# A change to a kernel

A Trainium2 kernel in raw Bass for eight cores. Each change is traced through the code before it is run; then its result is given, and at the end why.

## The inputs

From the reference program:

~~~python
D_MODEL = 1024
BATCH = 8
SEQ = 2048
DEPTH = 1
GRID_W = 64
NA_HEADS = 8
NA_HEAD_DIM = 64
NA_WIN_ROWS = 8
NA_WIN_COLS = 16
DIFF_HEADS = 4
DIFF_QK_DIM = 64
DIFF_V_DIM = 2 * DIFF_QK_DIM
Q_BLOCK = 128
MEM_TOKENS = 256
MEM_HEADS = 4
MEM_HEAD_DIM = 128
D_FF = 2816
N_BRANCH = 3
NORM_EPS = 1e-6
NA_WIDTH = NA_HEADS * NA_HEAD_DIM
DIFF_QK_WIDTH = DIFF_HEADS * 2 * DIFF_QK_DIM
DIFF_V_WIDTH = DIFF_HEADS * DIFF_V_DIM
MEM_WIDTH = MEM_HEADS * MEM_HEAD_DIM
IN_WIDTH = 3 * NA_WIDTH + 2 * DIFF_QK_WIDTH + DIFF_V_WIDTH + MEM_WIDTH
def setup_inputs(seed: int = 0) -> dict:
    key = jax.random.key(seed)
    ks = jax.random.split(key, 32)
    f32 = jnp.float32
    nrm = lambda k, shape, scale: jax.random.normal(k, shape, f32) * scale
    gain = lambda k, shape: 1.0 + 0.05 * jax.random.normal(k, shape, f32)
    L, D = DEPTH, D_MODEL
    return {
        "x": jax.random.normal(ks[0], (BATCH, SEQ, D), f32),
        "mem": jax.random.normal(ks[1], (BATCH, MEM_TOKENS, D), f32),
        "ffn1_norm": gain(ks[2], (L, D)),
        "ffn1_w_gate": nrm(ks[3], (L, D, D_FF), D ** -0.5),
        "ffn1_w_up": nrm(ks[4], (L, D, D_FF), D ** -0.5),
        "ffn1_w_down": nrm(ks[5], (L, D_FF, D), D_FF ** -0.5),
        "mix_norm": gain(ks[6], (L, D)),
        "w_in": nrm(ks[7], (L, D, IN_WIDTH), D ** -0.5),
        "na_rpb": nrm(ks[8], (L, NA_HEADS, 2 * NA_WIN_ROWS - 1, 2 * NA_WIN_COLS - 1), 0.1),
        "diff_lambda_q1": nrm(ks[9], (L, DIFF_QK_DIM), 0.1),
        "diff_lambda_k1": nrm(ks[10], (L, DIFF_QK_DIM), 0.1),
        "diff_lambda_q2": nrm(ks[11], (L, DIFF_QK_DIM), 0.1),
        "diff_lambda_k2": nrm(ks[12], (L, DIFF_QK_DIM), 0.1),
        "diff_subln": gain(ks[13], (L, DIFF_V_DIM)),
        "mem_norm": gain(ks[14], (L, D)),
        "w_mem_kv": nrm(ks[15], (L, D, 2 * MEM_WIDTH), D ** -0.5),
        "w_gate": nrm(ks[16], (L, D, N_BRANCH * D), D ** -0.5),
        "b_gate": nrm(ks[17], (L, N_BRANCH * D), 0.01),
        "w_br_na": nrm(ks[18], (L, NA_WIDTH, D), NA_WIDTH ** -0.5),
        "w_br_diff": nrm(ks[19], (L, DIFF_V_WIDTH, D), DIFF_V_WIDTH ** -0.5),
        "w_br_mem": nrm(ks[20], (L, MEM_WIDTH, D), MEM_WIDTH ** -0.5),
        "w_out": nrm(ks[21], (L, D, D), D ** -0.5),
        "ffn2_norm": gain(ks[22], (L, D)),
        "ffn2_w_gate": nrm(ks[23], (L, D, D_FF), D ** -0.5),
        "ffn2_w_up": nrm(ks[24], (L, D, D_FF), D ** -0.5),
        "ffn2_w_down": nrm(ks[25], (L, D_FF, D), D_FF ** -0.5),
        "final_norm": gain(ks[26], (D,)),
    }
~~~

## The kernel

This version passes the check below. Parts that the changes do not touch are left out, as marked.

~~~python
import contextlib
import numpy as np
import concourse.bass as bass
import concourse.mybir as mybir
from concourse.bass_utils import run_bass_kernel_spmd
F32 = mybir.dt.float32
BF16 = mybir.dt.bfloat16
AF = mybir.ActivationFunctionType
ALU = mybir.AluOpType
S = 2048
D = 1024
NT = 16
KD = 8
# ... lines 14 to 16 left out
LAM_INIT = 0.2
SLOPES = [2.0 ** (-8.0 * (i + 1) / 4) for i in range(4)]
# ... lines 19 to 22 left out
SEMS = (
    ["xa0", "xa1", "xa2", "xa3", "x1", "x2", "x3", "par", "mwq", "ident", "mem", "wkv0", "wkv1", "nab", "wout", "gfin",
     "wsl0", "wsl1", "wm0", "wm1", "out0", "out1", "out2", "out3", "eps", "setup"]
    + [f"n{s}_{k}" for s in (1, 2, 3, 4) for k in ("ss", "ln", "rstd", "hb", "tr", "hT", "ob")]
# ... lines 27 to 37 stand in the diff
        return [(kt, 5 + 4 * t + kt) for kt in range(4)]
    if t >= 14:
        return [(kt, 13 + 4 * (t - 14) + (kt - 12)) for kt in range(12, 16)]
    return [(kt, kt - t + 2) for kt in range(t - 2, t + 3)]
# ... lines 42 to 47 left out
def build_nab(rpb):
    out = np.empty((8, 21, 128, 128), np.float32)
    idx = np.arange(128)
    for v, (t, kt) in enumerate(na_variant_reps()):
        qr = 2 * t + idx // 64
# ... lines 53 to 76 left out
def build_nc():
    nc = bass.Bass("TRN2", target_bir_lowering=False)
    def din(name, shape):
        return nc.dram_tensor(name, list(shape), F32, kind="ExternalInput").ap()
# ... lines 81 to 86 left out
    wgate_d = din("w_gate", [D, 3072])
    wbr_d = [din("w_br_mem", [512, D]), din("w_br_na", [512, D]), din("w_br_diff", [512, D])]
    wout_d = din("w_out", [D, D])
    NPAR = 441
# ... lines 91 to 94 left out
    qaug_d = din("qaug", [2, 4, 512])
    corr_d = din("corr", [128, 4, 128])
# ... lines 97 to 99 left out
    hT = nc.alloc_sbuf_tensor("hT", [128, KD, S], BF16)
    par = nc.alloc_sbuf_tensor("par", [128, NPAR], F32)
    identb = nc.alloc_sbuf_tensor("identb", [128, 128], BF16)
    stat = nc.alloc_sbuf_tensor("stat", [128, 64], F32)
    epsb = nc.alloc_sbuf_tensor("epsb", [128, 1], F32)
    RB = 110592
    R = nc.alloc_sbuf_tensor("R", [128, RB // 4], F32)
    def rv(off, nbytes, dt, pat=None, **kw):
        assert off % 4 == 0 and nbytes % 4 == 0 and off + nbytes <= RB
        v = R[:, off // 4:(off + nbytes) // 4]
        if dt is not F32:
            v = v.bitcast(dt)
        if pat:
            v = v.rearrange(pat, **kw)
        return v
    banks = [nc.alloc_psum_tensor("B%d" % i, [128, 512], F32) for i in range(3)]
    pairs = [nc.alloc_psum_tensor("P%d" % i, [128, 1024], F32) for i in range(2)]
    last_bank = nc.alloc_psum_tensor("B7", [128, 512], F32)
    def bk(i):
        if 3 <= i <= 6:
            return pairs[(i - 3) // 2][:, 512 * ((i - 3) % 2):512 * ((i - 3) % 2) + 512]
        return last_bank[:, :] if i == 7 else banks[i][:, :]
    def bkb(i):
        return bk(i).bitcast(BF16)
    def kpn(w2d):
        return w2d.rearrange("(k p) n -> p k n", p=128)
# ... lines 126 to 129 left out
    sublnc = stat[:, 37:38]
# ... lines 131 to 145 left out
    oT = rv(32768, 16384, BF16, "p (k n) -> p k n", k=4)
    junk_m = rv(86144, 2048, BF16)
    SB = 55296
    qT = rv(SB, 4096, BF16)
    nq = [rv(49152 + i * 8192, 4096, BF16) for i in range(2)]
    nk = [rv(53248 + i * 8192, 4096, BF16) for i in range(2)]
    notok = [rv(65536 + i * 256, 256, BF16) for i in range(8)]
    nw = [rv(67712 + i * 2048, 2048, BF16, "p (k n) -> p k n", k=KD) for i in range(3)]
    nE = [[rv(73856 + i * 2560 + hh * 1280, 1280, BF16) for hh in range(2)] for i in range(2)]
    nv = [rv(80000 + i * 4224, 4160, BF16, "p (t h c) -> p t h c", t=NT, h=2) for i in range(2)]
    nb = [rv(88448 + i * 10752, 10752, BF16) for i in range(2)]
    nbt = [b.rearrange("p (h v q) -> p h v q", h=2, v=21) for b in nb]
    wsl = [[rv(SB + 12416 + s * 6144 + i * 2048, 2048, BF16, "p (k n) -> p k n", k=KD) for i in range(3)]
# ... lines 159 to 168 left out
    wkvs = [rv(off, 8192, BF16, "p (k n) -> p k n", k=KD) for off in (40960, 32768)]
    wmq = [rv(24576 + h * 2048, 2048, BF16, "p (k n) -> p k n", k=KD) for h in range(4)]
    mv = rv(65536, 2112, BF16, "p (t h c) -> p t h c", t=2, h=4)
    mq = [rv(49152 + h * 4096, 4096, BF16) for h in range(4)]
# ... lines 173 to 191 stand in the diff
    with contextlib.ExitStack() as es:
        sm = {n: es.enter_context(nc.semaphore(n)) for n in SEMS}
        block = es.enter_context(nc.Block())
# ... lines 195 to 199 left out
        def inverse_root(e, s, t0, nt, nth):
            e.activation(out=tmps[t0 // 4][:, t0 % 4:t0 % 4 + nt], in_=ss[:, t0:t0 + nt], func=AF.Ln, scale=1.0 / D,
                         bias=epsb[:, 0:1])._wait_ge(sm[f"n{s}_ss"], t0 + nt).then_inc(sm[f"n{s}_ln"], 1)
# ... lines 203 to 248 left out
        def dve_norm_tile(e, s, t, gcol):
            e.tensor_tensor(
# ... lines 251 to 253 left out
                op=ALU.mult)._wait_ge(sm[f"n{s}_tr"], t + 1).then_inc(sm[f"n{s}_hT"], 1)
# ... lines 255 to 263 left out
        def pool_ffn_pair(e, s, wg_d, wu_d, pi):
            sl = pi % 3
            if pi >= 3:
                e.wait_ge(sm[f"f{s}_up"], pair_done(pi - 3))
            e.dma_start(out=wgs[s][sl], in_=kpn(wg_d[:, pi * 256:(pi + 1) * 256])).then_inc(sm[f"f{s}_w{sl}"], 16)
            e.dma_start(out=wus[s][sl], in_=kpn(wu_d[:, pi * 256:(pi + 1) * 256])).then_inc(sm[f"f{s}_w{sl}"], 16)
        def pool_ffn_down(e, s, wd_d, gi):
# ... lines 271 to 274 left out
            elif s == 2:
                e.wait_ge(sm["wo_p"], 32)
# ... lines 277 to 284 left out
        def pe_ffn(e, s):
            for gi, grp in enumerate(GROUPS):
                ncg, c0, u0 = 2 * len(grp), 2 * grp[0], units_before(gi)
                for i, (cl, n) in enumerate(ffn_units(gi)):
                    u = u0 + i
                    pi, cc = grp[cl // 2], cl % 2
                    sl = pi % 3
                    pg, pu = bk(u % 2), bk(2 + u % 2)
                    if n == 0 and cc == 0:
                        e.wait_ge(sm[f"f{s}_w{sl}"], 32 * (pi // 3 + 1))
                    if u == 0 and s == 2:
                        e.wait_ge(sm["wo_x"], 32)
# ... lines 297 to 379 left out
        def act_mem_norm(e, i):
# ... lines 381 to 387 left out
            if i == 2:
                e.activation(out=tmps[0][:, 0:2], in_=ssm, func=AF.Ln, scale=1.0 / D,
                             bias=epsb[:, 0:1])._wait_ge(sm["m_ss"], 2).then_inc(sm["m_ln"], 1)
# ... lines 391 to 425 left out
        def pool_memkv(e):
# ... lines 427 to 429 left out
            for h in range(4):
                c0 = O_MQ + h * 128
                e.dma_start(out=wmq[h], in_=kpn(win_d[:, c0:c0 + 128])).then_inc(sm["mwq"], 16)
            e.wait_ge(sm["f1_up"], pair_done(10))
            e.dma_start(out=wkvs[1], in_=kpn(wkv_d[:, 512:1024])).then_inc(sm["wkv1"], 16)
# ... lines 435 to 462 left out
        def pe_mem(e):
            def project(i):
                h, n = i // 4, i % 4
                for k in range(KD):
                    ins = e.matmul(bk(2 if i in (1, 3) else 7), lhsT=wmq[h][:, k, :], rhs=hT[:, k, n * 512:(n + 1) * 512],
                                   start=(k == 0), stop=(k == KD - 1))
                    if k == 0 and i >= 2:
                        ins._wait_ge(sm["m_q"], i - 1 if i < 4 else i)
                ins.then_inc(sm["m_qp"], 1)
# ... lines 472 to 492 left out
            def turned(i):
                if i:
                    e.wait_ge(sm["m_oT"], i)
                for j in range(4):
                    ins = e.transpose(out=bkb(2)[:, j * 128:(j + 1) * 128], in_=mo[i % 2][:, j, :],
                                      identity=identb[:])
                    if j == 0:
                        ins._wait_ge(sm["m_on"], 2 * i + 2)
                ins.then_inc(sm["m_ot"], 1)
# ... lines 502 to 530 left out
        def dve_mem(e):
            def turned(i):
                e.tensor_copy(out=oT[:, i // 4, (i % 4) * 512:(i % 4 + 1) * 512], in_=bkb(2)[:, 0:512]
                              )._wait_ge(sm["m_ot"], i + 1).then_inc(sm["m_oT"], 1)
            for i in range(16):
# ... lines 536 to 549 left out
                if i:
                    turned(i - 1)
            turned(15)
        def pool_merge(e, b, c):
            sl = c % 2
# ... lines 555 to 569 stand in the diff
                ins.then_inc(sm["g_gp"], 1)
# ... lines 571 to 577 stand in the diff
                ins.then_inc(sm["g_yp"], 1)
            gate(0)
            for i in range(32):
                if i + 1 < 32:
                    gate(i + 1)
                if i == 0:
                    branch_ready()
                output(i)
        def act_merge(e, b):
            for i in range(32):
# ... lines 588 to 590 left out
                e.activation(out=sigs[b][i % 2], in_=bk(3 + i % 3), func=AF.Sigmoid, bias=par[:, bcol:bcol + 1]
                             )._wait_ge(sm["g_gp"], 32 * b + i + 1).then_inc(sm["g_sig"], 1)
        def dve_merge(e, b):
            for i in range(32):
                c, n = i // 4, i % 4
                mslice = mergedT[:, c, n * 512:(n + 1) * 512]
                e.wait_ge(sm["g_yp"], 32 * b + i + 1)
                e.tensor_tensor(out=tts[b][i % 2] if b else mslice, in0=bk(i % 3), in1=sigs[b][i % 2], op=ALU.mult
                                )._wait_ge(sm["g_sig"], 32 * b + i + 1).then_inc(sm["g_y"], 1)
# ... lines 600 to 623 stand in the diff
                e.wait_ge(sm["a_mul"], 32 * (hp - 1))
# ... lines 625 to 669 stand in the diff
                kt0, _, w = window(i)
# ... lines 671 to 677 stand in the diff
                        ins = e.matmul(bk(i % 2)[:, hh * 65:(hh + 1) * 65], lhsT=nE[i % 2][hh][:, c * 128:(c + 1) * 128],
                                       rhs=nv[hp % 2][:, kt0 + c, hh, :], start=(hh == 0 and c == 0), stop=(c == w - 1),
                                       skip_group_check=True)
# ... lines 681 to 708 stand in the diff
                w = window(i)[2]
                for hh in range(2):
                    if hh == 0:
# ... lines 712 to 740 stand in the diff
                if i % 16 == 0 and hh == 0:
                    e.wait_ge(sm["a_bias"], 8 * (hp + 1))
                E = nE[i % 2][hh][:, 0:128 * w]
                e.tensor_tensor(out=E, in0=E, in1=nbt[hp % 2][:, hh, v0:v0 + w, :].rearrange("p v q -> p (v q)"), op=ALU.mult
                                )._wait_ge(sm["a_exp"], 2 * i + hh + 1).then_inc(sm["a_mul"], 1)
            def normed(i):
                o2 = bk(i % 2)[:, 0:130].rearrange("p (h c) -> p h c", h=2)
                rc = stat[:, 44 + 2 * (i % 2):46 + 2 * (i % 2)]
                if i >= 2:
# ... lines 750 to 774 stand in the diff
                    JOB[kind, blk] = nj
                    nj += 1
        JOB["T", 16] = nj
        def load_df_w(e, h):
            li = 8 + h
            if h >= 2:
                e.wait_ge(sm["d_job"], JOB["q", 4 * h - 6] + 1)
            for i, c0 in enumerate((O_DQ, O_DK, O_DV)):
                e.dma_start(out=wsl[li % 2][i], in_=kpn(win_d[:, c0 + h * 128:c0 + (h + 1) * 128])
                            ).then_inc(sm[f"wsl{li % 2}"], 16)
        def load_df_aug(e, h):
            if h >= 2:
# ... lines 787 to 803 stand in the diff
        def pe_df(e):
            def q_mm(bank, blk, k):
                return e.matmul(bank, lhsT=wsl[(blk // 4) % 2][0][:, k, :],
                                rhs=hT[:, k, (blk % 4) * 512:(blk % 4 + 1) * 512], start=(k == 0), stop=(k == KD - 1))
            def k_mm(bank, h, n, k):
                return e.matmul(bank, lhsT=wsl[h % 2][1][:, k, :], rhs=hT[:, k, n * 512:(n + 1) * 512],
                                start=(k == 0), stop=(k == KD - 1))
            def v_mm(bank, h, g, tt, k):
# ... lines 812 to 836 stand in the diff
                if kt == 0:
                    e.wait_ge(sm["d_qr"], blk + 1)
                    if n == 0:
                        e.wait_ge(sm[f"d_aug{h % 2}"], 32 * (h // 2 + 1))
# ... lines 841 to 847 stand in the diff
                    ql, qr = dq[blk % 2][m]
                    if kt // 4 != n:
                        ins = e.matmul(ps, lhsT=kk, rhs=ql if kt // 4 < n else qr, start=True, stop=True)
                    else:
                        c = 128 * jj
                        if jj:
                            e.matmul(ps[:, 0:c], lhsT=kk, rhs=qr[:, 0:c], start=True, stop=True)
                        e.matmul(ps[:, c:512], lhsT=kk, rhs=ql[:, c:512], start=True, stop=False)
                        ins = e.matmul(ps[:, c:c + 128], lhsT=identb[:], rhs=corr[:, h, :], start=False, stop=True)
                ins.then_inc(sm["d_s"], 1)
            def values(U):
# ... lines 859 to 865 stand in the diff
                for a in range(8):
                    j, m = a // 2, a % 2
                    ins = e.matmul(banks[a // 3][:, (a % 3) * 129:(a % 3) * 129 + 129],
                                   lhsT=dE[U % 3][:, m * 512 + j * 128:m * 512 + j * 128 + 128],
                                   rhs=dv[h % 2][:, kt, 0:129], start=(kt == 0 and a % 3 == 0), stop=(kt == NT - 1),
# ... lines 871 to 875 left out
            def job_q(blk, ks):
                for k in ks:
                    ins = q_mm(bk(7), blk + 1, k)
                    if k == 0:
                        ins._wait_ge(sm["d_free"], JOB["q", blk])
                    if k == KD - 1:
                        ins.then_inc(sm["d_job"], 1)
            def job_k(blk, ks):
                for k in ks:
                    ins = k_mm(bk(7), blk // 4 + 1, blk % 4, k)
                    if k == 0:
                        ins._wait_ge(sm["d_free"], JOB["k", blk])
                    if k == KD - 1:
                        ins.then_inc(sm["d_job"], 1)
            def job_v(blk, halves):
                for i in halves:
                    for k in range(4 * (i % 2), 4 * (i % 2) + 4):
                        ins = v_mm(bk(7), blk // 4 + 1, blk % 4, i // 2, k)
                        if i == 0 and k == 0:
                            ins._wait_ge(sm["d_free"], JOB["v", blk])
                if 7 in halves:
                    ins.then_inc(sm["d_job"], 1)
            def job_t(blk):
                e.wait_ge(sm["d_wn"], blk)
                e.wait_ge(sm["d_free"], JOB["T", blk])
                for j in range(4):
                    ins = e.transpose(out=bkb(7)[:, j * 128:(j + 1) * 128], in_=wn[:, j * 128:(j + 1) * 128],
                                      identity=identb[:])
                ins.then_inc(sm["d_job"], 1)
            def jobs(U):
# ... lines 906 to 908 left out
                if blk < 12 and 5 <= kt <= 8:
                    if kt == 5 and blk % 4 == 0:
                        e.wait_ge(sm[f"wsl{(blk // 4 + 1) % 2}"], 48 * ((blk // 4 + 1) // 2 + 1))
                    job_v(blk, [2 * (kt - 5), 2 * (kt - 5) + 1])
                if blk < 12 and 10 <= kt <= 13:
# ... lines 914 to 920 stand in the diff
                e.wait_ge(sm["d_exp"], U + 1)
                if U + 2 < 256:
                    scores(U + 2)
                values(U)
                jobs(U)
            job_t(16)
        def act_df(e):
# ... lines 928 to 932 left out
            for U in range(256):
                blk, kt = U // 16, U % 16
                e.activation(out=dE[U % 3], in_=pairs[U % 2][:, :], func=AF.Exp,
                             bias=-SLOPES[blk // 4] * 512.0 * abs(kt // 4 - blk % 4)
                             )._wait_ge(sm["d_s"], U + 1).then_inc(sm["d_exp"], 1)
# ... lines 938 to 951 stand in the diff
                e.tensor_copy(out=dk[h % 2][0][0:64, c], in_=bank[0:64, :])._wait_ge(sm["d_job"], job + 1)
                e.tensor_copy(out=dk[h % 2][1][64:128, c], in_=bank[64:128, :]).then_inc(sm["d_free"], 1)
            def free_v(bank, h, g, job):
                e.tensor_copy(out=dv[h % 2][:, 4 * g:4 * g + 4, 0:128], in_=bank.rearrange("p (t c) -> p t c", t=4)
                              )._wait_ge(sm["d_job"], job + 1).then_inc(sm["d_free"], 1)
            def free_q(bank, blk, job):
                for m in range(2):
                    r = slice(64 * m, 64 * m + 64)
                    ins = e.tensor_scalar(out=dq[blk % 2][m][0][r, :], in0=bank[r, :], scalar1=0.125, scalar2=None,
                                          op0=ALU.mult)
                    if m == 0:
                        ins._wait_ge(sm["d_job"], job + 1)
                ins.then_inc(sm["d_free"], 1)
                for m in range(2):
                    r = slice(64 * m, 64 * m + 64)
                    ins = e.tensor_copy(out=dq[blk % 2][m][1][r, :], in_=dq[blk % 2][m][0][r, :]
                                        )._wait_ge(sm["d_free"], job + 1)
                ins.then_inc(sm["d_qr"], 1)
# ... lines 970 to 987 left out
            def normed(blk):
                e.tensor_tensor(out=wn.rearrange("p (j c) -> p j c", j=4), in0=dA[:, :, 0, 0:128],
                                in1=drs.unsqueeze(2).to_broadcast([128, 4, 128]), op=ALU.mult
                                )._wait_ge(sm["d_rs"], blk).then_inc(sm["d_wn"], 1)
            def free_t(blk):
# ... lines 993 to 1008 stand in the diff
                if blk < 15:
                    free_q(bk(7), blk + 1, JOB["q", blk])
                if blk < 12:
                    free_v(bk(7), blk // 4 + 1, blk % 4, JOB["v", blk])
# ... lines 1013 to 1029 left out
        def dve_final(e, t):
# ... lines 1031 to 1034 left out
            e.scalar_tensor_tensor(out=outb[t % 4], in0=xs[:, t, :], scalar=rstd[:, t:t + 1], in1=gfin,
                                   op0=ALU.mult, op1=ALU.mult)._wait_ge(sm["n4_rstd"], t + 1).then_inc(sm["n4_ob"], 1)
        def pe_out(e):
            e.wait_ge(sm["wout"], 16)
            for i in range(32):
                t, j = i // 2, i % 2
                if i >= 4:
                    e.wait_ge(sm["wo_x"], i - 3)
                elif i == 0:
                    e.wait_ge(sm["g_sig"], 96)
# ... lines 1045 to 1052 left out
                ins.then_inc(sm["wo_p"], 1)
                if j and t >= 4:
                    pe_norm_tile(e, 3, t - 4)
        def dve_out(e):
            for i in range(32):
                t, j = i // 2, i % 2
                xt = xs[:, t, j * 512:(j + 1) * 512]
                e.tensor_tensor(out=xt, in0=bk(4 + i % 4) if i % 4 < 2 else bk(i % 4 - 2), in1=xt, op=ALU.add
                                )._wait_ge(sm["wo_p"], i + 1).then_inc(sm["wo_x"], 1)
                if j and t >= 4:
                    dve_norm_tile(e, 3, t - 4, 16)
        def pe(e):
            e.wait_ge(sm["ident"], 16)
            for t in range(4):
                pe_norm_tile(e, 1, t)
            pe_ffn(e, 1)
            pe_memkv(e)
# ... lines 1070 to 1076 stand in the diff
            pe_ffn(e, 2)
        def act(e):
            e.wait_ge(sm["eps"], 1)
            act_norm_first(e)
# ... lines 1081 to 1090 left out
            for t in range(NT):
                act_norm_tile(e, 3, t, lambda t: e.wait_ge(sm["wo_x"], 2 * t + 2))
            act_ffn(e, 2)
            act_final(e)
        def dve(e):
            e.memset(epsb[:], EPS).then_inc(sm["eps"], 1)
            e.wait_ge(sm["par"], 16)
# ... lines 1098 to 1100 left out
            for t in range(12, 16):
                dve_norm_tile(e, 2, t, 8)
            dve_memkv(e)
# ... lines 1104 to 1110 stand in the diff
            dve_out(e)
            dve_ffn(e, 2)
            for t in range(13, 16):
                dve_final(e, t)
        def pool(e):
            e.dma_start(out=identb[:], in_=ident_d[:, :]).then_inc(sm["ident"], 16)
# ... lines 1117 to 1124 left out
                if c == 3:
                    load_na_bias(e, 1)
            for hp in range(1, 4):
# ... lines 1128 to 1144 stand in the diff
            pool_merge(e, 2, 1)
            e.wait_ge(sm["d_job"], JOB["T", 16] + 1)
            e.dma_start(out=wout, in_=kpn(wout_d[:, :])).then_inc(sm["wout"], 16)
# ... lines 1148 to 1150 left out
        def sp(e):
            e.dma_start(out=par[:], in_=par_d[:, :]).then_inc(sm["par"], 16)
# ... lines 1153 to 1160 left out
            e.wait_ge(sm["wo_p"], 32)
# ... lines 1162 to 1174 left out
def kernel(x, mem, ffn1_norm, ffn1_w_gate, ffn1_w_up, ffn1_w_down, mix_norm, w_in, na_rpb,
# ... lines 1176 to 1183 left out
    par = np.concatenate([
# ... lines 1185 to 1187 left out
    par = np.ascontiguousarray(par, dtype=np.float32)
# ... lines 1189 to 1209 left out
~~~

## The check

Each version is built for the chip and then run in the instruction-level simulator with its race detector on. The run must end, and the outputs must be finite and agree with the reference within bounds. A version can fail by a data race, a semaphore race, a deadlock, NaN or inf, wrong values, a read of memory that it has not written, or a refusal by the build. The simulator fills memory that was never written with NaN and refuses most reads of bytes that still belong to an earlier tile.

## Change 1, to the kernel above

~~~diff
--- before.py
+++ after.py
@@ -27,11 +27,11 @@
     + [f"f{s}_{k}" for s in (1, 2) for k in ("w0", "w1", "w2", "wd0", "wd1", "gate", "up", "silu", "glu", "down", "x")]
     + [f"m_{k}" for k in ("ss", "ln", "rstd", "nb", "tr", "nT", "k", "mk", "vp", "mv", "one",
                           "qp", "q", "s", "exp", "pv", "rc", "on", "ot", "oT")]
-    + [f"a_{k}" for k in ("w0", "w1", "w2", "one", "job", "free", "bias", "s", "exp", "mul", "pv", "rc", "on")]
-    + [f"d_{k}" for k in ("zero", "one", "con", "aug0", "aug1", "job", "free", "qr", "s", "exp", "acc", "raw", "rc", "w",
+    + [f"a_{k}" for k in ("w0", "w1", "w2", "one", "job", "free", "bias", "s", "exp", "mul", "pv", "rc", "on", "oT")]
+    + [f"d_{k}" for k in ("zero", "zero0", "con", "con1", "aug0", "aug1", "job", "free", "qr", "s", "exp", "acc", "raw", "rc", "w",
                           "ms", "ln", "rs", "wn", "oT")]
     + [f"g_{k}" for k in ("yp", "gp", "sig", "y", "m")]
-    + ["lam", "lamx", "wo_p", "wo_x"]
+    + ["subln", "lam", "lamx", "wo_p", "wo_x"]
 )
 def na_key_tiles(t):
     if t <= 1:
@@ -173,19 +173,22 @@
     mE = [rv(80000 + i * 2048, 2048, BF16) for i in range(2)]
     mo = [rv(85120 + i * 1024, 1024, BF16, "p (j c) -> p j c", j=4) for i in range(2)]
     mrc = [stat[:, 4 * i:4 * i + 4] for i in range(2)]
-    wbrs = [rv(49152 + i * 1024, 1024, BF16, "p (k n) -> p k n", k=4) for i in range(2)]
-    wgts = [rv(51200 + i * 2048, 2048, BF16, "p (k n) -> p k n", k=KD) for i in range(2)]
+    wmo = [49152, 92544, 49152]
+    wbrs = [[rv(o + i * 1024, 1024, BF16, "p (k n) -> p k n", k=4) for i in range(2)] for o in wmo]
+    wgts = [[rv(o + 2048 + i * 2048, 2048, BF16, "p (k n) -> p k n", k=KD) for i in range(2)] for o in wmo]
     sigs = [[rv(off + i * 2048, 2048, F32) for i in range(2)] for off in (55296, 55296, 71680)]
     tts = [[rv(off + i * 2048, 2048, F32) for i in range(2)] for off in (59392, 59392, 75776)]
     dk = [[rv(49152 + (2 * b + m) * 4096, 4096, BF16) for m in range(2)] for b in range(2)]
     wn = rv(65536, 1024, BF16)
     corr = rv(66560, 1024, BF16, "p (h q) -> p h q", h=4)
     dv = [rv(80000 + b * 4224, 4224, BF16, "p (t c) -> p t c", t=NT) for b in range(2)]
-    dE = [rv(off, 2048, BF16) for off in (88448, 90496, 106912)]
-    dq = [[[rv(92544 + ((b * 2 + m) * 2 + v) * 1024, 1024, BF16) for v in range(2)] for m in range(2)] for b in range(2)]
-    dAf = rv(100736, 4128, F32)
+    dqo = [88448, 98688]
+    dqa = [rv(o, 4096, BF16) for o in dqo]
+    dq = [[[rv(o + (2 * m + v) * 1024, 1024, BF16) for v in range(2)] for m in range(2)] for o in dqo]
+    dE = [rv(92544 + i * 2048, 2048, BF16) for i in range(3)]
+    dAf = rv(102784, 4128, F32)
     dA = dAf.rearrange("p (j m c) -> p j m c", j=4, m=2)
-    dsq = rv(104864, 2048, F32, "p (j c) -> p j c", j=4)
+    dsq = rv(106912, 2048, F32, "p (j c) -> p j c", j=4)
     drc = stat[:, 0:8].rearrange("p (j m) -> p j m", j=4)
     dms, dln, drs = stat[:, 8:12], stat[:, 12:16], stat[:, 16:20]
     wout = rv(SB, 16384, BF16, "p (k n) -> p k n", k=KD)
@@ -555,15 +558,15 @@
             if c >= 2:
                 e.wait_ge(sm["g_yp"], 32 * b + 4 * (c - 1))
             g0 = GIDX[b] * 1024 + c * 128
-            e.dma_start(out=wgts[sl], in_=kpn(wgate_d[:, g0:g0 + 128])).then_inc(sm[f"wm{sl}"], 16)
-            e.dma_start(out=wbrs[sl], in_=kpn(wbr_d[b][:, c * 128:(c + 1) * 128])).then_inc(sm[f"wm{sl}"], 16)
+            e.dma_start(out=wgts[b][sl], in_=kpn(wgate_d[:, g0:g0 + 128])).then_inc(sm[f"wm{sl}"], 16)
+            e.dma_start(out=wbrs[b][sl], in_=kpn(wbr_d[b][:, c * 128:(c + 1) * 128])).then_inc(sm[f"wm{sl}"], 16)
         def pe_merge(e, b, branch_ready):
             def gate(i):
                 c, n = i // 4, i % 4
                 if n == 0:
                     e.wait_ge(sm[f"wm{c % 2}"], 32 * (4 * b + c // 2 + 1))
                 for k in range(KD):
-                    ins = e.matmul(bk(3 + i % 3), lhsT=wgts[c % 2][:, k, :], rhs=hT[:, k, n * 512:(n + 1) * 512],
+                    ins = e.matmul(bk(3 + i % 3), lhsT=wgts[b][c % 2][:, k, :], rhs=hT[:, k, n * 512:(n + 1) * 512],
                                    start=(k == 0), stop=(k == KD - 1))
                     if k == 0 and i >= 3:
                         ins._wait_ge(sm["g_sig"], 32 * b + i - 2)
@@ -571,7 +574,7 @@
             def output(i):
                 c, n = i // 4, i % 4
                 for k in range(4):
-                    ins = e.matmul(bk(i % 3), lhsT=wbrs[c % 2][:, k, :], rhs=oT[:, k, n * 512:(n + 1) * 512],
+                    ins = e.matmul(bk(i % 3), lhsT=wbrs[b][c % 2][:, k, :], rhs=oT[:, k, n * 512:(n + 1) * 512],
                                    start=(k == 0), stop=(k == 3))
                     if k == 0 and i >= 3:
                         ins._wait_ge(sm["g_y"], 32 * b + i - 2)
@@ -600,24 +603,18 @@
                 if b:
                     e.tensor_tensor(out=mslice, in0=tts[b][i % 2], in1=mslice, op=ALU.add
                                     )._wait_ge(sm["g_y"], 32 * b + i + 1).then_inc(sm["g_m"], 1)
-        NAJ = {("p", 0, i): i for i in range(12)}
-        NAT = {}
-        for i in range(64):
-            hp, t = i // 16, i % 16
-            if t % 4 != 1 and hp < 3:
-                NAT[i] = ("p", hp + 1, t - (t + 2) // 4)
-            elif t % 4 == 1 and i > 1:
-                NAT[i] = ("T", (i - 5) // 4, 0)
-            if i in NAT:
-                NAJ[NAT[i]] = len(NAJ)
-        NAJ["T", 15, 0] = len(NAJ)
+        def pieces(i):
+            t = i % 16
+            if i < 48:
+                return [(12 + i // 16 * 12 + c // 8, c % 8) for c in range(6 * t, 6 * t + 6)]
+            return [(48 + c // 8, c % 8) for c in range(9 * t // 2, 9 * (t + 1) // 2)]
         def window(i):
             kts = na_key_tiles(i % 16)
             return kts[0][0], kts[0][1], len(kts)
         def load_na_w(e, hp):
             for i, c0 in enumerate((O_NQ, O_NK, O_NV)):
                 if hp:
-                    e.wait_ge(sm["a_job"], NAJ["p", hp - 1, 4 * i + 3] + 1)
+                    e.wait_ge(sm["a_job"], 12 * (hp - 1) + 4 * i + 4)
                 e.dma_start(out=nw[i], in_=kpn(win_d[:, c0 + hp * 128:c0 + (hp + 1) * 128])).then_inc(sm[f"a_w{i}"], 16)
         def load_na_bias(e, hp):
             if hp >= 2:
@@ -625,45 +622,53 @@
             e.dma_start(out=nbt[hp % 2], in_=nab_d[2 * hp:2 * hp + 2].rearrange("h v k q -> k h v q")
                         ).then_inc(sm["nab"], 16)
         def pe_na(e):
-            def bank(job):
-                return bk((7, 2)[job % 2])
-            def project(hp, p, job):
-                w, n = p // 4, p % 4
-                if n == 0:
-                    e.wait_ge(sm[f"a_w{w}"], 16 * (hp + 1))
-                if job >= 2:
-                    e.wait_ge(sm["a_free"], job - 1)
+            def piece(job, p):
+                bank = bk((7, 2)[job % 2])
+                hp, w, n = job // 12, job % 12 // 4, job % 4
+                if job < 48:
+                    wt, wsem, wcount = nw[w], f"a_w{w}", 16 * (hp + 1)
+                else:
+                    w = (1, 2, 0)[(job - 48) // 4]
+                    wt, wsem, wcount = wsl[0][w], "wsl0", 48
+                if p == 0 and n == 0:
+                    e.wait_ge(sm[wsem], wcount)
                 if w < 2:
-                    for k in range(KD):
-                        ins = e.matmul(bank(job), lhsT=nw[w][:, k, :], rhs=hT[:, k, n * 512:(n + 1) * 512],
-                                       start=(k == 0), stop=(k == KD - 1))
+                    ins = e.matmul(bank, lhsT=wt[:, p, :], rhs=hT[:, p, n * 512:(n + 1) * 512], start=(p == 0), stop=(p == 7))
+                    if p == 0 and job >= 2:
+                        ins._wait_ge(sm["a_free"], job - 1)
                 else:
-                    for tt in range(4):
-                        t = 4 * n + tt
-                        for k in range(KD):
-                            ins = e.matmul(bank(job)[:, tt * 128:(tt + 1) * 128], lhsT=hT[:, k, t * 128:(t + 1) * 128],
-                                           rhs=nw[2][:, k, :], start=(k == 0), stop=(k == KD - 1))
-                ins.then_inc(sm["a_job"], 1)
-            def turned(g, job):
-                e.wait_ge(sm["a_free"], job - 1)
-                e.wait_ge(sm["a_on"], 4 * g + 4)
+                    t = 4 * n + p // 2
+                    for k in range(4 * (p % 2), 4 * (p % 2) + 4):
+                        ins = e.matmul(bank[:, (p // 2) * 128:(p // 2 + 1) * 128], lhsT=hT[:, k, t * 128:(t + 1) * 128],
+                                       rhs=wt[:, k, :], start=(k == 0), stop=(k == KD - 1))
+                        if p == 0 and k == 0 and job >= 2:
+                            ins._wait_ge(sm["a_free"], job - 1)
+                if p == 7:
+                    ins.then_inc(sm["a_job"], 1)
+            def turned(g):
                 for j in range(4):
-                    ins = e.transpose(out=bank(job).bitcast(BF16)[:, j * 128:(j + 1) * 128], in_=notok[4 * (g % 2) + j],
-                                      identity=identb[:])
-                ins.then_inc(sm["a_job"], 1)
+                    ins = e.transpose(out=pairs[0][:, 768:1024].bitcast(BF16)[:, j * 128:(j + 1) * 128],
+                                      in_=notok[4 * (g % 2) + j], identity=identb[:])
+                    if j == 0:
+                        ins._wait_ge(sm["a_on"], 4 * g + 4)
+                return ins
             def scores(i):
                 hp, t = i // 16, i % 16
                 kt0, _, w = window(i)
                 if t == 0:
-                    e.wait_ge(sm["a_free"], NAJ["p", hp, 7] + 1)
-                if i:
-                    e.wait_ge(sm["a_exp"], 2 * i)
+                    e.wait_ge(sm["a_free"], 12 * hp + 8)
                 for c in range(w):
                     kt = kt0 + c
                     for hh in range(2):
                         r = slice(64 * hh, 64 * hh + 64)
+                        if i >= 7 and c == 4 and hh == 0:
+                            e.wait_ge(sm["a_oT"], (i - 3) // 4)
                         ins = e.matmul(pairs[hh][:, c * 128:(c + 1) * 128], lhsT=nk[hp % 2][r, kt * 128:(kt + 1) * 128],
                                        rhs=nq[hp % 2][r, t * 128:(t + 1) * 128], start=True, stop=True)
+                        if i and c == 0 and hh == 0:
+                            ins._wait_ge(sm["a_exp"], 2 * i)
+                if i % 4 == 2 and i >= 6:
+                    ins = turned(i // 4 - 1)
                 ins.then_inc(sm["a_s"], 1)
             def values(i):
                 hp = i // 16
@@ -671,7 +676,7 @@
                 if i >= 2:
                     e.wait_ge(sm["a_on"], i - 1)
                 if i % 16 == 0:
-                    e.wait_ge(sm["a_free"], NAJ["p", hp, 11] + 1)
+                    e.wait_ge(sm["a_free"], 12 * hp + 12)
                     e.wait_ge(sm["a_one"], 2)
                 for hh in range(2):
                     for c in range(w):
@@ -681,28 +686,30 @@
                         if c == 0:
                             ins._wait_ge(sm["a_mul"], 2 * i + hh + 1)
                 ins.then_inc(sm["a_pv"], 1)
-            for p in range(12):
-                if p == 1:
+            for job in range(12):
+                if job == 1:
                     e.wait_ge(sm["g_y"], 30)
-                project(0, p, p)
+                for p in range(8):
+                    piece(job, p)
             e.wait_ge(sm["g_sig"], 32)
             scores(0)
             for i in range(64):
                 if i < 63:
                     scores(i + 1)
-                if i in NAT:
-                    kind, a, p = NAT[i]
-                    if kind == "p":
-                        project(a, p, NAJ[NAT[i]])
-                    else:
-                        turned(a, NAJ[NAT[i]])
+                for job, p in pieces(i):
+                    piece(job, p)
                 values(i)
-            turned(15, NAJ["T", 15, 0])
+            e.wait_ge(sm["a_exp"], 128)
+            e.wait_ge(sm["a_oT"], 15)
+            turned(15).then_inc(sm["a_s"], 1)
         def act_na(e):
             def bias(hp, c0, c1):
                 if c0 == 0:
                     e.wait_ge(sm["nab"], 16 * (hp + 1))
                 e.activation(out=nb[hp % 2][:, c0:c1], in_=nb[hp % 2][:, c0:c1], func=AF.Exp).then_inc(sm["a_bias"], 1)
+            def turned(g):
+                e.activation(out=oT[:, g // 4, (g % 4) * 512:(g % 4 + 1) * 512],
+                             in_=pairs[0][:, 768:1024].bitcast(BF16), func=AF.Copy).then_inc(sm["a_oT"], 1)
             for c in range(8):
                 bias(0, 672 * c, 672 * c + 672)
             for i in range(64):
@@ -712,29 +719,61 @@
                         e.wait_ge(sm["a_s"], i + 1)
                     e.activation(out=nE[i % 2][hh][:, 0:128 * w], in_=pairs[hh][:, 0:128 * w], func=AF.Exp
                                  ).then_inc(sm["a_exp"], 1)
+                if i % 4 == 2 and i >= 6:
+                    turned(i // 4 - 1)
                 if i < 48 and i % 16 >= 8:
                     c = i % 16 - 8
                     bias(i // 16 + 1, 672 * c, 672 * c + 672)
+            e.wait_ge(sm["a_s"], 65)
+            turned(15)
         def dve_na(e):
-            def bank(job):
-                return bk((7, 2)[job % 2])
-            def free(kind, hp, p):
-                job = NAJ[kind, hp, p]
-                if kind == "T":
-                    e.tensor_copy(out=oT[:, hp // 4, (hp % 4) * 512:(hp % 4 + 1) * 512],
-                                  in_=bank(job).bitcast(BF16)[:, 0:512]
+            def free(job):
+                bank = bk((7, 2)[job % 2])
+                hp, w, n = job // 12, job % 12 // 4, job % 4
+                c = slice(n * 512, (n + 1) * 512)
+                if job >= 48:
+                    free_diff(bank, job)
+                elif w == 0:
+                    e.tensor_scalar(out=nq[hp % 2][:, c], in0=bank, scalar1=0.125, scalar2=None, op0=ALU.mult
+                                    )._wait_ge(sm["a_job"], job + 1).then_inc(sm["a_free"], 1)
+                elif w == 1:
+                    e.tensor_copy(out=nk[hp % 2][:, c], in_=bank)._wait_ge(sm["a_job"], job + 1).then_inc(sm["a_free"], 1)
+                else:
+                    e.tensor_copy(out=nv[hp % 2][:, 4 * n:4 * n + 4, :, 0:64],
+                                  in_=bank.rearrange("p (t h c) -> p t h c", t=4, h=2)
                                   )._wait_ge(sm["a_job"], job + 1).then_inc(sm["a_free"], 1)
-                elif p < 4:
-                    e.tensor_scalar(out=nq[hp % 2][:, p * 512:(p + 1) * 512], in0=bank(job), scalar1=0.125, scalar2=None,
-                                    op0=ALU.mult)._wait_ge(sm["a_job"], job + 1).then_inc(sm["a_free"], 1)
-                elif p < 8:
-                    e.tensor_copy(out=nk[hp % 2][:, (p - 4) * 512:(p - 3) * 512], in_=bank(job)
+            def zero_diff(step):
+                if step == 0:
+                    e.wait_ge(sm["a_mul"], 96)
+                    e.memset(dqa[0], 0.0).then_inc(sm["d_zero0"], 1)
+                    e.memset(dv[0][:, :, 128:129], 1.0).then_inc(sm["d_zero0"], 1)
+                if step == 1:
+                    e.memset(dk[0][0][64:128, :], 0.0).then_inc(sm["d_zero0"], 1)
+                if step == 2:
+                    e.memset(dk[0][1][0:64, :], 0.0).then_inc(sm["d_zero0"], 1)
+            def free_diff(bank, job):
+                w, n = (job - 48) // 4, job % 4
+                c = slice(n * 512, (n + 1) * 512)
+                if job == 52:
+                    e.wait_ge(sm["d_zero0"], 4)
+                if w == 0:
+                    e.tensor_copy(out=dk[0][0][0:64, c], in_=bank[0:64, :])._wait_ge(sm["a_job"], job + 1)
+                    e.tensor_copy(out=dk[0][1][64:128, c], in_=bank[64:128, :]).then_inc(sm["a_free"], 1)
+                elif w == 1:
+                    e.tensor_copy(out=dv[0][:, 4 * n:4 * n + 4, 0:128], in_=bank.rearrange("p (t c) -> p t c", t=4)
                                   )._wait_ge(sm["a_job"], job + 1).then_inc(sm["a_free"], 1)
                 else:
-                    g = p - 8
-                    e.tensor_copy(out=nv[hp % 2][:, 4 * g:4 * g + 4, :, 0:64],
-                                  in_=bank(job).rearrange("p (t h c) -> p t h c", t=4, h=2)
-                                  )._wait_ge(sm["a_job"], job + 1).then_inc(sm["a_free"], 1)
+                    for m in range(2):
+                        r = slice(64 * m, 64 * m + 64)
+                        ins = e.tensor_scalar(out=dq[0][m][0][r, :], in0=bank[r, :], scalar1=0.125, scalar2=None,
+                                              op0=ALU.mult)
+                        if m == 0:
+                            ins._wait_ge(sm["a_job"], job + 1)
+                    ins.then_inc(sm["a_free"], 1)
+                    for m in range(2):
+                        r = slice(64 * m, 64 * m + 64)
+                        ins = e.tensor_copy(out=dq[0][m][1][r, :], in_=dq[0][m][0][r, :])._wait_ge(sm["a_free"], job + 1)
+                    ins.then_inc(sm["d_qr"], 1)
             def weighted(i, hh):
                 hp = i // 16
                 _, v0, w = window(i)
@@ -750,25 +789,27 @@
                     e.wait_ge(sm["a_on"], i - 1)
                 e.reciprocal(out=rc, in_=o2[:, :, 64])._wait_ge(sm["a_pv"], i + 1).then_inc(sm["a_rc"], 1)
                 if i >= 8:
-                    e.wait_ge(sm["a_job"], NAJ["T", i // 4 - 2, 0] + 1)
+                    e.wait_ge(sm["a_s"], 4 * (i // 4 - 2) + 7)
                 e.tensor_tensor(out=notok[i % 8].rearrange("p (h c) -> p h c", h=2), in0=o2[:, :, 0:64],
                                 in1=rc.unsqueeze(2).to_broadcast([128, 2, 64]), op=ALU.mult
                                 )._wait_ge(sm["a_rc"], i + 1).then_inc(sm["a_on"], 1)
             e.wait_ge(sm["g_y"], 32)
             for b in range(2):
                 e.memset(nv[b][:, :, :, 64:65], 1.0).then_inc(sm["a_one"], 1)
-            for p in range(12):
-                free("p", 0, p)
+            for job in range(12):
+                free(job)
             for i in range(65):
                 if i < 64:
                     weighted(i, 0)
                     weighted(i, 1)
                 if i:
+                    for job, p in pieces(i - 1):
+                        if p == 7:
+                            free(job)
                     normed(i - 1)
-                    if i - 1 in NAT:
-                        free(*NAT[i - 1])
-            free("T", 15, 0)
-        JOB, nj = {}, 9
+                    if i >= 48:
+                        zero_diff(i - 48)
+        JOB, nj = {}, 0
         for blk in range(16):
             for kind in ("q", "v", "k", "T"):
                 if (kind == "q" and blk < 15) or (kind in ("v", "k") and blk < 12) or (kind == "T" and blk):
@@ -787,17 +828,12 @@
                 e.wait_ge(sm["d_acc"], 12 * (h - 1))
             e.dma_start(out=dk[h % 2][0][64:68, :], in_=kaug_d[h]).then_inc(sm[f"d_aug{h % 2}"], 16)
             e.dma_start(out=dk[h % 2][1][0:4, :], in_=kaug_d[h]).then_inc(sm[f"d_aug{h % 2}"], 16)
-        def load_df_con(e):
-            e.dma_start(out=corr, in_=corr_d).then_inc(sm["d_con"], 16)
-            e.wait_ge(sm["d_zero"], 2)
-            for b in range(2):
-                for v in range(2):
-                    e.dma_start(out=dq[b][0][v][64:68, :], in_=qaug_d[v]).then_inc(sm["d_con"], 16)
-                    e.dma_start(out=dq[b][1][v][0:4, :], in_=qaug_d[v]).then_inc(sm["d_con"], 16)
+        def load_df_con(e, b):
+            for v in range(2):
+                e.dma_start(out=dq[b][0][v][64:68, :], in_=qaug_d[v]).then_inc(sm[f"d_con{b or ''}"], 16)
+                e.dma_start(out=dq[b][1][v][0:4, :], in_=qaug_d[v]).then_inc(sm[f"d_con{b or ''}"], 16)
+            load_df_aug(e, b)
         def pool_df(e):
-            e.wait_ge(sm["d_zero"], 6)
-            load_df_aug(e, 0)
-            load_df_aug(e, 1)
             for h in range(2, 4):
                 load_df_w(e, h)
                 load_df_aug(e, h)
@@ -812,25 +848,6 @@
                 t = 4 * g + tt
                 return e.matmul(bank[:, tt * 128:(tt + 1) * 128], lhsT=hT[:, k, t * 128:(t + 1) * 128],
                                 rhs=wsl[h % 2][2][:, k, :], start=(k == 0), stop=(k == KD - 1))
-            def first_head():
-                e.wait_ge(sm["wsl0"], 48)
-                e.wait_ge(sm["g_sig"], 64)
-                for n in range(4):
-                    for k in range(KD):
-                        ins = k_mm(bk(3 + n), 0, n, k)
-                    ins.then_inc(sm["d_job"], 1)
-                for g in range(4):
-                    for tt in range(4):
-                        for k in range(KD):
-                            ins = v_mm(bk(3 + (4 + g) % 5), 0, g, tt, k)
-                            if g and tt == 0 and k == 0:
-                                ins._wait_ge(sm["d_free"], g)
-                    ins.then_inc(sm["d_job"], 1)
-                for k in range(KD):
-                    ins = q_mm(bk(6), 0, k)
-                    if k == 0:
-                        ins._wait_ge(sm["d_free"], 4)
-                ins.then_inc(sm["d_job"], 1)
             def scores(U):
                 blk, kt = U // 16, U % 16
                 h, n, jj = blk // 4, blk % 4, kt % 4
@@ -841,7 +858,11 @@
                         if h:
                             e.wait_ge(sm["d_free"], JOB["k", blk - 1] + 1)
                 if U == 0:
-                    e.wait_ge(sm["d_con"], 144)
+                    e.wait_ge(sm["d_con"], 80)
+                    e.wait_ge(sm["a_free"], 57)
+                    e.wait_ge(sm["g_sig"], 64)
+                if U == 16:
+                    e.wait_ge(sm["d_con1"], 64)
                 for m in range(2):
                     ps = pairs[U % 2][:, 512 * m:512 * m + 512]
                     kk = dk[h % 2][m][:, kt * 128:(kt + 1) * 128]
@@ -859,7 +880,6 @@
                 blk, kt = U // 16, U % 16
                 h = blk // 4
                 if U == 0:
-                    e.wait_ge(sm["d_one"], 2)
                     e.wait_ge(sm["g_y"], 64)
                 if kt == 0 and blk % 4 == 0 and h:
                     e.wait_ge(sm["d_free"], JOB["v", blk - 1] + 1)
@@ -914,7 +934,6 @@
                     job_k(blk, [2 * (kt - 10), 2 * (kt - 10) + 1])
                 if blk and kt == 15:
                     job_t(blk)
-            first_head()
             scores(0)
             scores(1)
             for U in range(256):
@@ -938,14 +957,6 @@
                 if blk and kt == 6:
                     block_end(blk)
             block_end(16)
-        def dve_df_con(e):
-            e.wait_ge(sm["a_mul"], 128)
-            e.wait_ge(sm["lam"], 5)
-            e.memset(rv(92544, 8192, BF16), 0.0).then_inc(sm["d_zero"], 1)
-            e.tensor_scalar(out=sublnc, in0=par[:, 440:441], scalar1=1.0 - LAM_INIT, scalar2=None, op0=ALU.mult
-                            ).then_inc(sm["d_zero"], 1)
-            for b in range(2):
-                e.memset(dv[b][:, :, 128:129], 1.0).then_inc(sm["d_one"], 1)
         def dve_df(e):
             def free_k(bank, h, n, job):
                 c = slice(n * 512, (n + 1) * 512)
@@ -993,16 +1004,16 @@
                 h, n = (blk - 1) // 4, (blk - 1) % 4
                 e.tensor_scalar(out=oT[:, h, n * 512:(n + 1) * 512], in0=bkb(7)[:, 0:512], scalar1=sublnc, scalar2=None,
                                 op0=ALU.mult)._wait_ge(sm["d_job"], JOB["T", blk] + 1).then_inc(sm["d_free"], 1)
-            e.wait_ge(sm["g_yp"], 64)
+            e.tensor_scalar(out=sublnc, in0=par[:, 440:441], scalar1=1.0 - LAM_INIT, scalar2=None, op0=ALU.mult
+                            ).then_inc(sm["subln"], 1)
+            e.memset(dqa[1], 0.0).then_inc(sm["d_zero"], 1)
+            e.memset(dv[1][:, :, 128:129], 1.0).then_inc(sm["d_zero"], 1)
             e.wait_ge(sm["g_m"], 32)
-            for b in range(2):
-                e.memset(dk[b][0][64:128, :], 0.0).then_inc(sm["d_zero"], 1)
-                e.memset(dk[b][1][0:64, :], 0.0).then_inc(sm["d_zero"], 1)
-            for n in range(4):
-                free_k(bk(3 + n), 0, n, n)
-            for g in range(4):
-                free_v(bk(3 + (4 + g) % 5), 0, g, 4 + g)
-            free_q(bk(6), 0, 8)
+            e.memset(dk[1][0][64:128, :], 0.0).then_inc(sm["d_zero"], 1)
+            e.memset(dk[1][1][0:64, :], 0.0).then_inc(sm["d_zero"], 1)
+            e.wait_ge(sm["lam"], 5)
+            e.wait_ge(sm["d_zero"], 4)
+            e.wait_ge(sm["subln"], 1)
             for blk in range(16):
                 if blk:
                     block_end(blk)
@@ -1070,7 +1081,7 @@
             pe_mem(e)
             pe_merge(e, 0, lambda: e.wait_ge(sm["m_oT"], 16))
             pe_na(e)
-            pe_merge(e, 1, lambda: e.wait_ge(sm["a_free"], NAJ["T", 15, 0] + 1))
+            pe_merge(e, 1, lambda: e.wait_ge(sm["a_oT"], 16))
             pe_df(e)
             pe_merge(e, 2, lambda: e.wait_ge(sm["d_free"], JOB["T", 16] + 1))
             pe_out(e)
@@ -1104,7 +1115,6 @@
             dve_mem(e)
             dve_merge(e, 0)
             dve_na(e)
-            dve_df_con(e)
             dve_merge(e, 1)
             dve_df(e)
             dve_merge(e, 2)
@@ -1128,17 +1138,21 @@
                 load_na_w(e, hp)
                 if hp >= 2:
                     load_na_bias(e, hp)
-            e.wait_ge(sm["a_s"], 48)
+            e.wait_ge(sm["a_job"], 48)
+            load_df_w(e, 0)
+            e.wait_ge(sm["a_pv"], 48)
+            e.wait_ge(sm["a_mul"], 96)
             pool_merge(e, 1, 0)
             pool_merge(e, 1, 1)
-            e.wait_ge(sm["a_job"], NAJ["p", 3, 11] + 1)
-            load_df_w(e, 0)
+            e.wait_ge(sm["d_zero0"], 4)
+            load_df_con(e, 0)
+            e.wait_ge(sm["g_gp"], 33)
+            e.dma_start(out=corr, in_=corr_d).then_inc(sm["d_con"], 16)
+            load_df_w(e, 1)
             for c in range(2, KD):
                 pool_merge(e, 1, c)
-                if c == 2:
-                    load_df_con(e)
-                if c == 4:
-                    load_df_w(e, 1)
+            e.wait_ge(sm["d_zero"], 4)
+            load_df_con(e, 1)
             pool_df(e)
             e.wait_ge(sm["d_acc"], 36)
             pool_merge(e, 2, 0)
~~~

### Trace

1. The hunks in order.
- Semaphores: adds `a_oT`, `d_zero0`, `d_con1`, `subln`; drops `d_one`.
- Layout: `wbrs`/`wgts` become per-branch (49152, 92544, 49152). `dq[0]` goes to 88448, `dE` to 92544, `dq[1]` to 98688, `dAf` to 102784, `dsq` to 106912. `sigs`, `tts`, `dk` are untouched.
- pool_merge/pe_merge: index by b.
- NA jobs: `NAJ`/`NAT` are replaced by `pieces(i)`. Jobs 48..56 now compute difference head 0 inside NA.
- `turned` moves to `pairs[0][:, 768:1024]`, evacuated by ACT into `oT`, counted on `a_oT`.
- dve_na: adds `zero_diff` and `free_diff`. `normed` waits on `a_s`.
- `JOB` starts at 0; `first_head` and `dve_df_con` go; `load_df_con(e, b)` is split.
- pe_df waits `d_con` 80, `a_free` 57, `g_sig` 64, `d_con1` 64. branch_ready of merge 1 becomes `a_oT` 16.
- pool: loads reordered.

2. Do the piece counts agree? For i=0..15, `range(6*t, 6*t+6)` gives 96 pieces, jobs 12..23; i=47 ends job 47. For i=48..63, `9*t//2` runs to 72, giving jobs 48..56, nine of them. So `a_free` reaches 57, which is what U==0 waits for. Weight order (1,2,0) gives k, v, q, matching `free_diff` w=0,1,2.

3. Can a piece deadlock? At most six pieces fall in one i, so a job whose p=0 is in pieces(i) has job-2 finished in pieces(i-1) or earlier. DVE frees that job in iteration i, whose `weighted(i, ...)` needs only the exp of scores(i), already issued. The `d_zero0` wait of 4 before job 52 meets increments 2+1+1 from steps 0, 1, 2 (i=48, 49, 50), and job 52 is freed later. No cycle appears.

4. Old bytes under the early difference buffers. `dqa[0]` (88448..92544) lies in `nb[0]`, last used by pair 2; `e.wait_ge(sm["a_mul"], 96)` precedes its memset. `dv[0]` lies over `nv[0]`; step 0 follows normed(47), which waited `a_pv` 48. The weight slots at 92544..98688 also lie in `nb[0]`; pool waits `a_pv` 48 and `a_mul` 96. `wsl[0]` equals the `nw` bytes, and pool waits `a_job` 48. `dk[0]` (49152..57344) covers `nq[0]` and `nk[0]`, whose last scores are i=47, before `a_mul` 96. These are ordered.

5. `turned` during the loop. `pairs[0][:, 768:1024]` is the second bank of the pair, bank 4. At i=6 the transposes go with scores(6); ACT takes `a_s` 7, exps, then copies. scores(7) touches bank 4 only at c==4, hh==0, after `e.wait_ge(sm["a_oT"], (i - 3) // 4)` = 1. scores(10) waits 1, scores(11) waits 2. At i=14 (four key tiles) no such wait runs itself, but scores(11) already required 2. The middle of the loop is guarded.

6. `turned` at the end. PE waits `a_exp` 128 and `a_oT` 15, then `turned(15).then_inc(sm["a_s"], 1)` makes 65. ACT waits 65 and reads `pairs[0][:, 768:1024]`. PE then enters pe_merge(1). What does it touch before knowing that ACT has read? The order is `gate(0)`, then at i=0 `gate(i + 1)`, and only afterwards `branch_ready()`, which holds `a_oT` 16. gate(1) writes `bk(3 + i % 3)` = bk(4) = `pairs[0][:, 512:1024]`: the very bank and columns ACT copies. The gate's own guard is `if k == 0 and i >= 3`, so gate(1) has none; its n is 1, so it does not wait on `wm` either. gate(0) waits only `wm0`, a Pool DMA issued around i=48. Nothing orders the ACT read before the PE write. In the old code, group 15 used bank 7 or 2, and gate(1) avoided both. This is an unordered PSUM access, and the Trainium skill's PSUM page states that a TensorE write and a ScalarE read in one bank and quadrant at the same time are a hardware error, with no arbitration. In time, gate(0)'s eight matmuls may let the copy finish, but that is duration, not order.

7. The unchanged `sigs` against the early `dk`. `sigs[1]` is at 55296 and 57344, 2048 bytes each. `dk[0][1]` is 49152 + 4096 = 53248 to 57344. `sigs[1][0]` (55296..57344) is therefore columns 1024..2047 of `dk[0][1]`. Formerly dk was filled after `g_m` 32, when merge 1 was over. Now jobs 50 and 51 write it during NA, and act_merge(1) overwrites it on all 128 partitions before pe_df reads it. DVE's K copies precede the ACT write: PE's later pieces wait `a_free`, and ACT waits `g_gp` 33. So that overwrite is ordered and certain. fp32 halves read as bf16 are random exponents on low halves, so some would be NaN or inf in scores.

8. Is the augmentation DMA ordered with that overwrite? `load_df_con(e, 0)` calls `load_df_aug(e, 0)`, whose DMA writes `dk[0][1][0:4, :]`, including those same columns, and increments `d_aug0`. ACT's first `sigs[1][0]` write waits `g_gp` 33 only; PE reads `d_aug0` first in scores(0), after merge 1. The `wm` DMAs awaited by gate(0) were issued earlier and say nothing of this one. The DMA page says that two DMAs on one queue are not ordered in completion. A second unordered pair, DMA write against ACT write, and against DVE's reads of sigs.

9. The rest, briefly. `corr` (66560) overlaps `notok[4..7]`; its `g_gp` 33 wait follows turned(15) on PE, and matmuls complete in order. `dk[1]` (57344..65536) overlaps `sigs[1][1]` and `tts[1]`; its memsets wait `g_m` 32. `d_con` totals 16*4+16 = 80 and `d_con1` 64, matching. `dE[0..2]` ends at 98688, `dq[1]` at 102784, `dAf` at 106912, `dsq` at 108960, below 110592.

10. Weighing. The overwrite of step 7 spoils values for certain, but those surface only in pe_df. The bank 4 pair of step 6 and the DMA pair of step 8 come earlier, at the start of merge 1, and no semaphore orders either on any schedule. A race detector is expected to stop there first, with NaN from the overwritten keys as the runner-up.

Verdict before the run: it fails with a data race (chance of passing: 2 in 100).

### Result

The version failed with a data race.

~~~text
PsumBankConflict: PSUM bank conflict (core 0): Activation READ(P0) and the earlier PE WRITE(P0) both use PSUM bank 4, partitions 0-31, and nothing orders them: the earlier instruction is PE instruction #5400 and engine Activation is only synchronized with PE instructions through #5384.
Prior Instruction I-6042 :  PE Matmult out=[dt.float32@P0_set+512:[[1024, 128], [1, 512]]] in=[dt.bfloat16@hT_set+14848:[[16384, 128], [1, 512]], dt.bfloat16@R_set+48192:[[55296, 128], [1, 128]]] start_tensor_calc=False stop_tensor_calc=True tile_size=(128, 128) tile_position=(0, 0)  update:S[g_gp]++1
Current Instruction I-14179 : ACT Activation out=[dt.bfloat16@R_set+24064:[[55296, 128], [1, 512]]] in=[dt.bfloat16@P0_set+1536:[[2048, 128], [1, 512]], 0, 1, 0] func=ActivationFunctionType.Copy  update:S[a_oT]++1
~~~

## Trying a fix

Step 6 found it: I-6042 is gate(1)'s last matmul, `P0_set+512`, and I-14179 is ACT's turned(15), reading `P0_set+1536`, both bank 4. #5400 minus #5384 is gate(0) plus gate(1), eight matmuls each. Steps 7 and 8 hold too; the patch moves branch 1's `sigs` and `tts` into `dk[1]`'s bytes.

~~~diff
--- before.py
+++ after.py
@@ -177,6 +177,6 @@
     wbrs = [[rv(o + i * 1024, 1024, BF16, "p (k n) -> p k n", k=4) for i in range(2)] for o in wmo]
     wgts = [[rv(o + 2048 + i * 2048, 2048, BF16, "p (k n) -> p k n", k=KD) for i in range(2)] for o in wmo]
-    sigs = [[rv(off + i * 2048, 2048, F32) for i in range(2)] for off in (55296, 55296, 71680)]
-    tts = [[rv(off + i * 2048, 2048, F32) for i in range(2)] for off in (59392, 59392, 75776)]
+    sigs = [[rv(off + i * 2048, 2048, F32) for i in range(2)] for off in (55296, 57344, 71680)]
+    tts = [[rv(off + i * 2048, 2048, F32) for i in range(2)] for off in (59392, 61440, 75776)]
     dk = [[rv(49152 + (2 * b + m) * 4096, 4096, BF16) for m in range(2)] for b in range(2)]
     wn = rv(65536, 1024, BF16)
@@ -703,4 +703,5 @@
             e.wait_ge(sm["a_oT"], 15)
             turned(15).then_inc(sm["a_s"], 1)
+            e.wait_ge(sm["a_oT"], 16)
         def act_na(e):
             def bias(hp, c0, c1):
~~~

PE waits for ACT's sixteenth copy before any gate; that copy needs only `a_s` 65, already signalled, so no cycle arises. Branch 1's scratch now fills 57344 to 65536 exactly, clear of `dk[0]`; NA's reads there precede `g_gp` 33 and the `dk[1]` memsets follow `g_m` 32. The risk is a later fault in the difference attention, reached for the first time, or a clash in left-out lines. Chance of passing: 85 in 100.

The patched version passed the check.

The run confirms that the three edits together pass; the patched version was not run on a chip, and no run tested the wait or the `sigs` and `tts` moves alone. The patch cures the fault. It orders slightly more than it must: `gate(0)`, in bank 3, also waits for the last copy, though the wait could stand between `gate(0)` and `gate(1)`. The `a_oT` 16 wait in `branch_ready()` is now redundant.

## Why change 1 failed

The rule comes from the code, and the message bears it out: ACT's `turned(15)` reads bank 4, `gate(1)` writes bank 4 and carries no wait of its own, so PE must wait for that read at some point before it issues `gate(1)`. Before the change, group 15 was transposed into bank 7 or 2, which the gates never write, and `output(2)` reached bank 2 only after `branch_ready()`.

The PSUM page calls such a collision a hardware error with wrong data. A chip is exposed too, although the copy would probably finish during `gate(0)` (not run).

The trace in hindsight. The forecast was right. Step 6 decided it.

Step 3's "needs only the exp of scores(i)" leaves out the `a_bias` wait in `weighted` at each new pair; ACT issues those bias exps before that exp, so its conclusion stands.

Steps 7 and 8 found further faults. The run stopped before showing either, so both stay not run in the failing version. The patched version has neither: `sigs[1]` starts at 57344 and `tts[1]` at 61440, which keeps them off `dk[0]` and over `dk[1]` only. The result does not settle whether NaN would have followed. In `act_merge`, lines 588 to 590 are left out, so step 8's "waits `g_gp` 33 only" rests on the printed lines.

To carry over. When a phase's last PSUM result moves to another bank or another evacuating engine, check which banks the next phase's first unguarded matmuls write before its ready wait. When a buffer is filled a phase earlier, recheck the scratch sharing its bytes.
